# A change to a kernel

A Trainium2 kernel in raw Bass for eight cores. Each change is traced through the code before it is run; then its result is given, and at the end why.

## The inputs

From the reference program:

~~~python
D_MODEL = 2048
BATCH = 2
SEQ = 4096
DEPTH = 4
DEC_BATCH = 8
DEC_SEQ = 16
PAST_LEN = 4096
CHUNK = 64
CONV_DIM = D_MODEL // 4
CONV_WIDTH = 31
SWA_HEAD_DIM = 64
SWA_DIM = D_MODEL // 2
SWA_HEADS = SWA_DIM // SWA_HEAD_DIM
SWA_KV_HEADS = 2
SWA_GROUP = SWA_HEADS // SWA_KV_HEADS
SWA_KV_DIM = SWA_KV_HEADS * SWA_HEAD_DIM
WINDOW = 128
WIN_CHUNKS = WINDOW // CHUNK
MEM_TOKENS = 256
MEM_HEADS = 4
MEM_DIM = D_MODEL // 4
MEM_HEAD_DIM = MEM_DIM // MEM_HEADS
MIX_DIM = CONV_DIM + SWA_DIM + MEM_DIM
NUM_BUCKETS = 32
MAX_DISTANCE = 128
EPS = 1e-6
NEG_INF = -1e30
SWA_SCALE = SWA_HEAD_DIM ** -0.5
MEM_SCALE = MEM_HEAD_DIM ** -0.5
IN_SPLITS = (CONV_DIM, CONV_DIM, CONV_DIM, SWA_DIM, SWA_KV_DIM, SWA_KV_DIM, SWA_DIM, MEM_DIM, MEM_DIM)
IN_DIM = sum(IN_SPLITS)
def setup_inputs(seed: int = 0) -> dict:
    key = jax.random.key(seed)
    ks = jax.random.split(key, 24)
    f32 = jnp.float32
    n = lambda k, s: jax.random.normal(k, s, f32)
    n_win = min(WINDOW, PAST_LEN)
    return {
        "x_prompt": n(ks[0], (BATCH, SEQ, D_MODEL)),
        "x_sample": n(ks[1], (DEC_BATCH, DEC_SEQ, D_MODEL)),
        "mem_prompt": n(ks[2], (BATCH, MEM_TOKENS, D_MODEL)),
        "cache_swa_k": n(ks[3], (DEPTH, DEC_BATCH, n_win, SWA_KV_HEADS, SWA_HEAD_DIM)),
        "cache_swa_v": n(ks[4], (DEPTH, DEC_BATCH, n_win, SWA_KV_HEADS, SWA_HEAD_DIM)),
        "cache_conv": 0.5 * n(ks[5], (DEPTH, DEC_BATCH, CONV_WIDTH - 1, CONV_DIM)),
        "cache_mem_k": n(ks[6], (DEPTH, DEC_BATCH, MEM_TOKENS, MEM_HEADS, MEM_HEAD_DIM)),
        "cache_mem_v": n(ks[7], (DEPTH, DEC_BATCH, MEM_TOKENS, MEM_HEADS, MEM_HEAD_DIM)),
        "norm_g": 1.0 + 0.02 * n(ks[8], (DEPTH, D_MODEL)),
        "w_in": n(ks[9], (DEPTH, D_MODEL, IN_DIM)) * D_MODEL ** -0.5,
        "conv_w": n(ks[10], (DEPTH, CONV_WIDTH, CONV_DIM)) * CONV_WIDTH ** -0.5,
        "conv_b": 0.02 * n(ks[11], (DEPTH, CONV_DIM)),
        "conv_ln_g": 1.0 + 0.02 * n(ks[12], (DEPTH, CONV_DIM)),
        "conv_ln_b": 0.02 * n(ks[13], (DEPTH, CONV_DIM)),
        "w_pw": n(ks[14], (DEPTH, CONV_DIM, CONV_DIM)) * CONV_DIM ** -0.5,
        "b_pw": 0.02 * n(ks[15], (DEPTH, CONV_DIM)),
        "swa_sinks": n(ks[16], (DEPTH, SWA_HEADS)),
        "mem_norm_g": 1.0 + 0.02 * n(ks[17], (DEPTH, D_MODEL)),
        "w_mem_kv": n(ks[18], (DEPTH, D_MODEL, 2 * MEM_DIM)) * D_MODEL ** -0.5,
        "rel_bias": 0.5 * n(ks[19], (NUM_BUCKETS, SWA_HEADS)),
        "w_out": n(ks[20], (DEPTH, MIX_DIM, D_MODEL)) * MIX_DIM ** -0.5,
        "final_norm_g": 1.0 + 0.02 * n(ks[21], (D_MODEL,)),
    }
~~~

## The kernel

This version passes the check below. Parts that the changes do not touch are left out, as marked.

~~~python
import numpy as np
from contextlib import ExitStack
import concourse.bass as bass
import concourse.mybir as mybir
from concourse.bass_utils import run_bass_kernel_spmd
F32 = mybir.dt.float32
BF16 = mybir.dt.bfloat16
U8 = mybir.dt.uint8
ALU = mybir.AluOpType
AF = mybir.ActivationFunctionType
AX = mybir.AxisListType
L = 4
D = 2048
KC = 16
TW = 1536
TWS = TW + 16
NCH = 38
NPAR = 172
EPS = 1e-6
NEG = -1e30
NSLOT = 6
def prepare(x_prompt, x_sample, mem_prompt, cache_swa_k, cache_swa_v, cache_conv, cache_mem_k,
# ... lines 23 to 60 left out
    def pc(v, n):
        return np.asarray(v, np.float32).reshape(n, 128).T
# ... lines 63 to 75 left out
    def t5_np(rel):
        half, exact = 16, 8
        side = np.where(rel > 0, half, 0)
        n = np.abs(rel)
        nf = np.maximum(n, 1).astype(np.float32)
        large = exact + (np.log(nf / np.float32(exact)) / np.float32(np.log(128 / 8)) * np.float32(half - exact)).astype(np.int32)
        large = np.minimum(large, half - 1)
        return side + np.where(n < exact, n, large)
# ... lines 84 to 127 left out
def kernel(**inputs):
    in_maps = prepare(**inputs)
    nc = build_program()
    res = run_bass_kernel_spmd(nc, in_maps, core_ids=list(range(8)))
    return assemble(res.results)
# ... lines 133 to 159 left out
def main_start(l):
    return 128 * (l + 1)
def thirds(t0, parts):
    n = (TW - t0) // 64
    out = []
    for i in range(parts):
        k = n // parts + (1 if i < n % parts else 0)
        out.append((t0, 64 * k + (16 if i == parts - 1 else 0)))
        t0 += 64 * k
    return out
def main_tiles(l):
    return thirds(main_start(l), 3)
def key_tiles(l):
    return thirds(128 * l, 4 if l == 0 else 3)
def glu_tiles(l):
    t = main_tiles(l)
    if l == 0:
        return [(96, 512), (608, 480), (1088, 464)]
    return [(t[0][0] - 32, t[0][1] + 32)] + t[1:]
def value_groups(l):
    j = list(range(l, 12)) + ["s"]
    return [j[i:i + 4] for i in range(0, len(j), 4)]
def tiles_of(l, m):
    return glu_tiles(l) if m < 8 else main_tiles(l)
def kind_of(m):
    return "val" if m < 4 else "glu" if m < 8 else "gate" if m < 12 or 22 <= m < 30 or m >= 34 else "q" if m < 22 else "cq"
def gate_slot(m):
    return m - 8 if m < 12 else m - 18 if m < 30 else m - 22
def swa_items(l):
    return [(c, half) for c in range(2 * (l + 1), 24) for half in range(2)] + [("s", 0)]
def mem_items(l):
    return list(range(l + 1, 12)) + ["s"]
def unit(m, i):
    return ("in", m, i)
def out_units():
    return [(m, i) for m in range(12) for i in range(3)] + [(m, i) for i in range(3) for m in range(12, 16)]
def plan(l):
# ... lines 197 to 233 left out
    for u in range(12):
# ... lines 235 to 242 left out
        if u < nb:
            st.append(("mnrm", u))
        if i == 0 and c < 3:
            st.append(("dg", c + 1))
        if u < nb:
# ... lines 248 to 265 left out
PLAN = [(l,) + s for l in range(L) for s in plan(l)]
# ... lines 267 to 281 left out
def final_key(s):
    l, kind = s[0], s[1]
    return ("mv", l, 1) if kind == "mv" else (kind, l) + s[2:]
def ring_table():
    order, last = [], {}
    for n, s in enumerate(PLAN):
        for b in blocks_of(s):
            if b not in last:
                order.append(b)
            last[b] = n
    return order, {k: (i % NSLOT, i // NSLOT) for i, k in enumerate(order)}, last
def attention_numbers():
    no = {}
    for s in PLAN:
        if s[1] in ("qk", "mqk"):
            no[(s[1], s[0], s[2])] = len(no)
    return no
ATT = attention_numbers()
# ... lines 300 to 303 left out
    def take(key, bank):
        table[key] = (bank, held[bank])
        held[bank] += 1
    def rotate(key, name, banks):
        take(key, banks[rr[name] % len(banks)])
        rr[name] += 1
# ... lines 310 to 343 left out
def th_table():
    no, end = {}, []
    for s in PLAN:
        l, kind = s[0], s[1]
        if kind == "in" and kind_of(s[2]) == "glu":
            no[s] = len(end)
            end.append(("in", l, s[2] - 4, s[3]))
        elif kind == "in" and kind_of(s[2]) == "gate":
            no[s] = len(end)
            end.append(("in", l, s[2], s[3]))
# ... lines 354 to 358 left out
NORM_ORDER = list(range(12)) + ["s"]
def place(parts, limit):
    off, out = 0, {}
    for name, shape, dt in parts:
        nb = int(np.prod(shape[1:])) * (2 if dt == BF16 else 4)
        off = (off + 63) // 64 * 64
        out[name] = (off, nb, shape, dt)
        off += nb
    assert off <= limit, (off, limit)
    return out
RQ, RU, RD, RK, RP = 22784, 12416, 15872, 6208, 10240
PARTS = {
# ... lines 371 to 375 left out
    "u": place([("uT", [128, 4, TWS], BF16)], RU),
    "xo": place([("xo%d" % i, [128, 512], F32) for i in range(6)], RU),
    "xn1": place([("xn", [128, KC, 128], F32)], RU),
    "swa": place([("bias", [128, 8, 192], F32), ("bias_s", [128, 2, 144], F32), ("sx0", [128, 4, 193], F32),
# ... lines 380 to 391 left out
NXO = 6
NTH = 2
def build_program():
    nc = bass.Bass("TRN2", target_bir_lowering=False)
    with ExitStack() as es:
        build_body(nc, es)
    mybir.codegen_inst_isa_subclasses(nc)
    return nc
def build_body(nc, es):
    def din(name, shape):
        return nc.dram_tensor(name, list(shape), F32, kind="ExternalInput").ap()
    def dout(name, shape):
        return nc.dram_tensor(name, list(shape), F32, kind="ExternalOutput").ap()
# ... lines 405 to 415 left out
    xscr = nc.dram_tensor("xscr", [128, KC, TWS], F32).ap()
    def sb(name, shape, dt):
        return es.enter_context(nc.sbuf_tensor(name, list(shape), dt))
# ... lines 419 to 422 left out
    ru = sb("ru", [128, RU], U8)
# ... lines 424 to 457 left out
    psb = [es.enter_context(nc.psum_tensor("ps%d" % i, [128, 512], F32)) for i in range(8)]
    def carve(region, part, name):
        off, nb, shape, dt = PARTS[part][name]
        ap = region[:, off:off + nb].bitcast(dt)
        return ap.rearrange("p (a b) -> p a b", a=shape[1]) if len(shape) == 3 else ap
# ... lines 463 to 475 left out
    sqt = [carve(rp, "sqt", "sqt%d" % i) for i in range(2)]
    xo = [carve(ru, "xo", "xo%d" % i) for i in range(NXO)]
    xn = [carve(rd, "xn0", "xn"), carve(ru, "xn1", "xn"), carve(rp, "xn2", "xn")]
    sqn = carve(rd, "xn0", "sq")
# ... lines 480 to 491 left out
    def memnT(l):
        return memnT0 if l == 0 else memnT_later
    def mst(target, k):
        return mst_first[k % 2] if target == 0 else mst_later[k % 2]
    def acc(l):
        return acc_f if l + 1 == L else acc_l
    def xfin(m):
        return xf_lo[:, m, :] if m < 12 else xf_hi[:, m - 12, :]
    sem = lambda name: es.enter_context(nc.semaphore(name))
# ... lines 501 to 516 left out
    lnr_set = sem("lnr_set"); cen_set = sem("cen_set"); cvn_set = sem("cvn_set"); hpar_set = sem("hpar_set"); pw_done = sem("pw_done")
    xo_land = [sem("xo_land%d" % i) for i in range(NXO)]
    xo_st = [sem("xo_st%d" % i) for i in range(NXO)]
    xo_got = sem("xo_got"); sq_add = sem("sq_add"); rstd_set = sem("rstd_set"); h_scaled = sem("h_scaled")
    y_set = sem("y_set"); y_st = sem("y_st")
# ... lines 522 to 532 left out
    for s in PLAN:
        for k in [s] if s[1] == "in" and kind_of(s[2]) == "gate" else [s + (c,) for c in range(4)] if s[1] == "lnb" else []:
            th_count[k] = len(th_count) + 1
    def wait_full(e, key):
        b, k = bank[key]
        e.wait_ge(ps_full[b], k + 1)
        return psb[b]
    def wait_freed(e, key):
        b, k = bank[key]
        e.wait_ge(ps_free[b], k + 1)
    def freed(key):
        return ps_free[bank[key][0]]
    def scaled_tiles(l, upto):
        return 3 * (l - 1) + sum(1 for t0, n in key_tiles(l) if t0 < upto)
    def swa_first(l):
        return ATT[("qk", l, 0)]
    def swa_keys(l, a):
        c = swa_items(l)[a][0]
        t = c // 2
        return (t - 1, t, 0) if c % 2 == 0 else (t, t - 1, 64)
    def pv_wait(e, no):
        l, kind, a = ATT_ITEMS[no]
        if kind == "mqk":
            wait_full(e, ("mo", l, a))
        else:
            c, half = swa_items(l)[a]
            if c != "s" and half == 0:
                e.wait_ge(pv_half, half_no[(l, c)] + 1)
            else:
                wait_full(e, ("o", l, c))
    ATT_ITEMS = [(k[1], k[0], k[2]) for k in ATT]
    half_no = {k: i for i, k in enumerate((l, c) for l in range(L) for c in range(2 * (l + 1), 24))}
    exp_no = {no: i for i, no in enumerate(exp_order)}
    def exp_count(no):
        return exp_no[no] + 1
    with nc.Block() as block:
        @block.gpsimd
        def _(e):
            def fetch(n):
# ... lines 572 to 574 left out
                if n >= NSLOT:
                    old = ring_order[n - NSLOT]
                    if old[0] == "mv" and old[2] < 3:
                        e.wait_ge(mv_part, 3 * old[1] + old[2] + 1)
                    else:
# ... lines 580 to 583 left out
            def caches(l):
                e.dma_start(out=ksT[:, 0:128], in_=ckT_d[l]).then_inc(cache_land, 16)
                e.dma_start(out=cvb[:], in_=cv_d[l]).then_inc(cache_land, 16)
                e.dma_start(out=cmkb[:], in_=cmkT_d[l]).then_inc(cache_land, 16)
                e.dma_start(out=cmvb[:], in_=cmv_d[l]).then_inc(cache_land, 16)
                e.dma_start(out=wpw[:], in_=w_pw_d[l].rearrange("p (m f) -> p m f", m=4)).then_inc(cache_land, 16)
# ... lines 590 to 597 left out
            for i, s in enumerate(PLAN):
                l, kind = s[0], s[1]
                if kind == "out" and s[2] > 0:
                    m, t = s[2], s[3]
                    t0, n = main_tiles(l)[t]
# ... lines 603 to 606 left out
                        e.wait_ge(sq_add, add_no[(l, m - 1, t)] + 1)
                    e.tensor_tensor(out=acc(l)[:, a0:a0 + n], in0=acc(l)[:, a0:a0 + n], in1=sqt[r % 2][:, 0:n], op=ALU.add).then_inc(sq_add, 1)
                elif kind == "in" and s == (0, "in", 14, 2):
                    caches(0)
                elif kind == "pw" and s[2] == 2 and l + 1 < L:
                    wait_full(e, ("pw", l, 2, 3))
                    caches(l + 1)
                for n in after.get(i, ()):
                    fetch(n)
        @block.sync
        def _(e):
            e.dma_start(out=par[0][:], in_=params_d[0]).then_inc(par_land, 16)
            def load_norm(j):
                k = NORM_ORDER.index(j)
                if k >= 3:
                    e.wait_ge(norm_done, k - 2)
                if j == "s":
                    e.dma_start(out=xn[k % 3][:, :, 0:16], in_=xT_d[:, :, TW:TWS]).then_inc(xn_land[k % 3], 16)
                else:
                    e.dma_start(out=xn[k % 3], in_=xT_d[:, :, j * 128:(j + 1) * 128]).then_inc(xn_land[k % 3], 16)
            def load_mem(s):
                k = mst_no[s]
                q = s[2]
                if k >= 2:
                    p = mst_order[k - 2]
                    if p[1] == "msq":
                        e.wait_ge(msq_set, p[2] + 1)
                    else:
                        e.wait_ge(mem_set, 4 * p[3] + p[2] + 1)
                target = 0 if s[1] == "msq" else s[3]
                e.dma_start(out=mst(target, k), in_=memT_d[:, 4 * q:4 * q + 4, :]).then_inc(mst_land[k % 2], 16)
            def stored(l):
                for i in range(NXO):
                    n = sum(1 for k in range(len(xo_order)) if k % NXO == i and xo_order[k][0] < l)
                    if n:
                        e.wait_ge(xo_st[i], 16 * n)
            def load_xo(k):
                l, m, i = xo_order[k]
                t0, n = main_tiles(l)[i]
                if k >= NXO and xo_order[k - NXO][0] + 1 < L:
                    e.wait_ge(xo_st[k % NXO], 16 * (k // NXO))
                    e.wait_ge(xo_got, k - NXO + 1)
                elif k >= NXO:
                    wait_freed(e, ("out",) + xo_order[k - NXO])
                src = xT_d if l == 0 else xscr
                e.dma_start(out=xo[k % NXO][:, 0:n], in_=src[:, m, t0:t0 + n]).then_inc(xo_land[k % NXO], 16)
            load_norm(0)
            load_norm(1)
            load_norm(2)
            e.dma_start(out=snk[:], in_=sinks_d.rearrange("l p c -> p l c")).then_inc(const_land, 16)
            e.dma_start(out=fpar[:], in_=fparams_d).then_inc(const_land, 16)
            for j in NORM_ORDER[3:]:
                load_norm(j)
            for s in PLAN:
                l, kind = s[0], s[1]
                if kind in ("msq", "mem"):
                    if mst_no[s] == 0:
                        load_mem(mst_order[0])
                    if mst_no[s] + 1 < len(mst_order):
                        t = mst_order[mst_no[s] + 1]
                        if not (t[1] == "mem" and t[2] == 0 and t[3] > 0):
                            load_mem(t)
                elif kind == "mk" and s[2] == 0:
                    e.dma_start(out=cc32[:], in_=ccT_d[l]).then_inc(cc_land, 16)
                    e.dma_start(out=ocs_o[l][:, :, 0:14], in_=ccT_d[l][:, :, 16:30]).then_inc(cache_st, 16)
                    e.dma_start(out=oks_o[l][:, 0:112], in_=ckT_d[l][:, 16:128]).then_inc(cache_st, 16)
                    e.dma_start(out=ovs_o[l][0:112, :], in_=cv_d[l][16:128, :]).then_inc(cache_st, 16)
                    if l + 1 < L:
                        e.dma_start(out=par[(l + 1) % 2][:], in_=params_d[l + 1]).then_inc(par_land, 16)
                elif kind == "mv":
                    for h in range(4):
                        wait_freed(e, ("mk", l, h))
                        e.dma_start(out=omk_o[l][:, h, :], in_=kvs[h % 2][:, 0:256]).then_inc(kv_st[h % 2], 16)
                    for mt in range(2):
                        wait_freed(e, ("mv", l, mt))
                        e.dma_start(out=omv_o[l][:, mt, :], in_=kvs[mt][:, :]).then_inc(kv_st[mt], 16)
                    if l == 0:
                        e.wait_ge(norm_done, len(NORM_ORDER))
                    else:
                        e.wait_ge(h_scaled, 3 * l)
                    e.wait_ge(kvb_set, 6 * (l + 1))
                    e.wait_ge(kv_st[0], 48 * (l + 1))
                    e.wait_ge(kv_st[1], 48 * (l + 1))
                    e.dma_start(out=bias.rearrange("p a b -> p (a b)"), in_=bias_d).then_inc(bias_land, 16)
                    e.dma_start(out=bias_s.rearrange("p a b -> p (a b)"), in_=bias_s_d).then_inc(bias_land, 16)
                elif kind == "key" and s[2] == len(key_tiles(l)) - 1:
                    wait_freed(e, ("key", l, s[2]))
                    e.dma_start(out=okp_o[l], in_=k32[:, 0:128]).then_inc(key_st, 16)
                    e.dma_start(out=oks_o[l][:, 112:128], in_=k32[:, 128:144]).then_inc(key_st, 16)
                elif kind == "in" and s[2] == 14 and s[3] == 2:
                    wait_freed(e, ("vtok", l, len(value_groups(l)) - 1))
                    e.dma_start(out=ovp_o[l], in_=v32).then_inc(key_st, 16)
                    e.dma_start(out=ovs_o[l][112:128, :], in_=vs32[:]).then_inc(key_st, 16)
                elif kind == "conv" and s[2:] == (0, 1):
                    e.wait_ge(u_scaled, l + 1)
                    e.dma_start(out=ocp_o[l], in_=u32[:, :, 0:30]).then_inc(conv_st, 16)
                    e.dma_start(out=ocs_o[l][:, :, 14:30], in_=u32[:, :, 30:46]).then_inc(conv_st, 16)
                elif kind == "pw" and s[2] == 0:
                    wait_full(e, ("conv", l, 3, 2))
                    stored(l)
                    for k in range(48 * l, 48 * l + 5):
                        load_xo(k)
                elif kind == "out":
                    m, i = s[2], s[3]
                    k = xo_no[(l, m, i)]
                    t0, n = main_tiles(l)[i]
                    if l + 1 < L:
                        wait_freed(e, ("out", l, m, i))
                        e.dma_start(out=xscr[:, m, t0:t0 + n], in_=xo[k % NXO][:, 0:n]).then_inc(xo_st[k % NXO], 16)
                    if k + 5 < 48 * (l + 1):
                        load_xo(k + 5)
                    if k == 48 * l + 2 and l + 1 < L:
                        e.wait_ge(ln_out, 12 * (l + 1))
                        load_mem((l, "mem", 0, l + 1))
                elif kind == "y":
                    m = s[2]
                    e.wait_ge(y_set, m + 2)
                    e.dma_start(out=yT_o[:, m, :], in_=xfin(m)).then_inc(y_st, 16)
                    if m == 0:
                        e.dma_start(out=ysT_o, in_=xsf).then_inc(y_st, 16)
            e.wait_ge(y_st, 16 * (KC + 1))
            e.wait_ge(kv_st[0], 48 * L)
            e.wait_ge(kv_st[1], 48 * L)
            e.wait_ge(conv_st, 32 * L)
            e.wait_ge(key_st, 64 * L)
            e.wait_ge(cache_st, 48 * L)
            stored(L - 1)
        @block.tensor
        def _(e):
            def begin(key):
                b, k = bank[key]
                if k:
                    e.wait_ge(ps_free[b], k)
                return psb[b]
            def full(key):
                return ps_full[bank[key][0]]
            def weights(b):
                s, k = slot[b]
                e.wait_ge(w_land[s], 16 * (k + 1))
                return ring[s]
            e.wait_ge(ones_set, 1)
            e.wait_ge(cast_land, 32)
            for s in PLAN:
                l, kind = s[0], s[1]
                if kind == "norm":
                    j = s[2]
                    n = 16 if j == "s" else 128
                    e.wait_ge(norm_sq, NORM_ORDER.index(j) + 1)
                    ps = begin(("norm", l, j))
                    for c in range(KC):
                        mm = e.matmul(ps[:, 0:n], lhsT=onesD[:], rhs=sqn[:, c, 0:n], start=(c == 0), stop=(c == KC - 1))
                    mm.then_inc(full(("norm", l, j)), 1)
                elif kind == "msq":
                    q = s[2]
                    e.wait_ge(msq_set, q + 1)
                    if q == 0:
                        begin(("msq", l))
                    ps = psb[bank[("msq", l)][0]]
                    for c in range(4):
                        mm = e.matmul(ps[:, 0:256], lhsT=onesD[:], rhs=sqm[:, c, :], start=(q == 0 and c == 0), stop=(q == 3 and c == 3))
                    if q == 3:
                        mm.then_inc(full(("msq", l)), 1)
                    else:
                        mm.then_inc(msq_mm, 1)
                elif kind == "mk":
                    w = weights(("mk", l, s[2]))
                    e.wait_ge(mem_set, 4 * (l + 1))
                    ps = begin(("mk", l, s[2]))
                    for kc in range(KC):
                        mm = e.matmul(ps[:, 0:256], lhsT=w[:, kc * 128:(kc + 1) * 128], rhs=memnT(l)[:, kc, :], start=(kc == 0), stop=(kc == KC - 1))
                    mm.then_inc(full(("mk", l, s[2])), 1)
                elif kind == "mv":
                    ps = [begin(("mv", l, mt)) for mt in range(2)]
                    for b in range(4):
                        w = weights(("mv", l, b))
                        for k in range(4):
                            kc = 4 * b + k
                            for mt in range(2):
                                mm = e.matmul(ps[mt][:, :], lhsT=memnT(l)[:, kc, mt * 128:(mt + 1) * 128], rhs=w[:, k * 512:(k + 1) * 512],
                                              start=(kc == 0), stop=(kc == KC - 1))
                                if kc == KC - 1:
                                    mm.then_inc(full(("mv", l, mt)), 1)
                        if b < 3:
                            mm.then_inc(mv_part, 1)
                elif kind == "key":
                    i = s[2]
                    t0, n = key_tiles(l)[i]
                    w = weights(("in", l, 12))
                    if l == 0:
                        e.wait_ge(norm_done, min((t0 + n + 127) // 128, 13))
                    else:
                        e.wait_ge(h_scaled, scaled_tiles(l, t0 + n))
                    ps = begin(("key", l, i))
                    for kc in range(KC):
                        mm = e.matmul(ps[:, 0:n], lhsT=w[:, kc * 128:(kc + 1) * 128], rhs=hT[:, kc, t0:t0 + n], start=(kc == 0), stop=(kc == KC - 1))
                    mm.then_inc(full(("key", l, i)), 1)
                elif kind == "vtok":
                    g = value_groups(l)[s[2]]
                    w = weights(("in", l, 13))
                    if l == 0:
                        e.wait_ge(norm_done, 13 if g[-1] == "s" else g[-1] + 1)
                    else:
                        e.wait_ge(h_scaled, scaled_tiles(l, TWS if g[-1] == "s" else 128 * g[-1] + 128))
                    ps = begin(("vtok", l, s[2]))
                    for x, j in enumerate(g):
                        t0, n = (TW, 16) if j == "s" else (128 * j, 128)
                        for kc in range(KC):
                            mm = e.matmul(ps[0:n, x * 128:(x + 1) * 128], lhsT=hT[:, kc, t0:t0 + n], rhs=w[:, kc * 128:(kc + 1) * 128],
                                          start=(kc == 0), stop=(kc == KC - 1))
                    mm.then_inc(full(("vtok", l, s[2])), 1)
                elif kind == "in":
# ... lines 818 to 938 left out
                elif kind == "conv":
                    c, i = s[2], s[3]
                    t0, n = main_tiles(l)[i]
                    if c == 0 and i == 0:
                        wait_freed(e, ("in", l, 3, 2))
                    if i == 0:
# ... lines 945 to 969 left out
                elif kind == "pw":
                    i = s[2]
                    n = main_tiles(l)[i][1]
                    e.wait_ge(ln_out, 12 * l + 4 * i + 4)
                    if l == 0 and i == 0:
                        e.wait_ge(cache_land, 80)
                    for m in range(4):
# ... lines 977 to 980 left out
                elif kind == "out":
                    m, i = s[2], s[3]
                    t0, n = main_tiles(l)[i]
                    w = weights(("wo", l, m))
                    if m == 0 and i == 0:
                        wait_freed(e, ("o", l, "s"))
                        wait_freed(e, ("mo", l, len(mem_items(l)) - 1))
                    ps = begin(("out", l, m, i))
                    for x, kc in enumerate(list(range(4, KC)) + list(range(4))):
                        if kc == 0 and m == 0:
                            e.wait_ge(pw_done, 12 * l + 4 * i + 4)
                        mm = e.matmul(ps[:, 0:n], lhsT=w[:, kc * 128:(kc + 1) * 128], rhs=gy[:, kc, t0 - 128:t0 - 128 + n], start=(x == 0), stop=(x == KC - 1))
                    mm.then_inc(full(("out", l, m, i)), 1)
                elif kind in ("rstd", "fin"):
                    i = s[2]
                    p = l - 1 if kind == "rstd" and i == 2 else l
                    t0, n = main_tiles(p)[i]
                    a0 = t0 - main_start(p)
# ... lines 999 to 1002 left out
        def _(e):
            def th_buffer(no):
                if no >= NTH:
                    old = th_end[no - NTH]
                    if old[0] == "ln":
                        e.wait_ge(ln_out, 12 * old[1] + 4 * old[2] + old[3] + 1)
                    else:
                        wait_freed(e, old)
                return th[no % NTH]
            for s in PLAN:
                l, kind = s[0], s[1]
                P_ = par[l % 2]
# ... lines 1015 to 1069 left out
                elif kind == "vtok":
# ... lines 1071 to 1073 left out
                    whole = [j for j in g if j != "s"]
                    if l > 0 and g[-1] == "s":
                        e.wait_ge(key_st, 64 * l)
                    if 11 in whole:
# ... lines 1078 to 1088 left out
                elif kind == "in":
# ... lines 1090 to 1105 left out
                    elif what == "glu":
                        x = th_buffer(th_no[s])
                        ps = wait_full(e, key)
                        e.activation(out=x[:, 0:n], in_=ps[:, 0:n], func=AF.Tanh, scale=0.5).then_inc(freed(key), 1)
                        if m == 4 and i == 0:
                            e.wait_ge(cc_land, 16 * (l + 1))
                            e.activation(out=usT[:, :, 0:30], in_=cc32[:, :, :], func=AF.Copy, scale=2.0).then_inc(us_old, 1)
# ... lines 1113 to 1128 left out
                        wait_freed(e, ("qk", l, s[2], kv))
                        if c == "s":
                            mm = e.activation(out=pb[no % 3][:, kv, 0:145], in_=sx[s[2] % 2][:, kv, 0:145], func=AF.Exp, scale=-1.0,
                                              bias=nm[no % 2][:, kv:kv + 1], accum_out=den[no % 2][:, kv:kv + 1])
                        else:
                            for p in range(2):
                                x = kv * 2 + p
                                mm = e.activation(out=pb[no % 3][:, x, 0:193], in_=sx[s[2] % 2][:, x, 0:193], func=AF.Exp, scale=-1.0,
                                                  bias=nm[no % 2][:, x:x + 1], accum_out=den[no % 2][:, x:x + 1])
                    mm.then_inc(p_exp, 1)
                elif kind in ("tp", "mtp"):
                    a = s[2]
                    no = ATT[("qk" if kind == "tp" else "mqk", l, a)]
                    key = ("t", no)
                    ps = wait_full(e, key)[:, :].bitcast(BF16)
                    if no >= 2:
                        pv_wait(e, no - 2)
                    x = pt[no % 2]
                    if kind == "mtp":
                        n = 16 if mem_items(l)[a] == "s" else 128
                        e.activation(out=x[:, 0:8 * n], in_=ps[:, 0:8 * n], func=AF.Copy).then_inc(freed(key), 1)
                    elif swa_items(l)[a][0] == "s":
                        e.activation(out=x[:, 0:256], in_=ps[:, 0:256], func=AF.Copy)
                        e.activation(out=x[0:16, 512:768], in_=ps[0:16, 512:768], func=AF.Copy).then_inc(freed(key), 1)
                    else:
                        o = swa_keys(l, a)[2]
                        e.activation(out=x[:, 0:512], in_=ps[:, 0:512], func=AF.Copy)
                        e.activation(out=x[o:o + 64, 512:1024], in_=ps[o:o + 64, 512:1024], func=AF.Copy).then_inc(freed(key), 1)
                elif kind == "mqk":
                    no = ATT[("mqk", l, s[2])]
                    n = 16 if mem_items(l)[s[2]] == "s" else 128
                    if no >= 3:
                        wait_full(e, ("t", no - 3))
                    if no >= 2:
                        e.wait_ge(p_nrm, no - 1)
                    for hp in range(2):
                        key = ("mqk", l, s[2], hp)
                        ps = wait_full(e, key)
                        e.wait_ge(nm_set, 2 * mem_no[(l, s[2])] + hp + 1)
                        for h in (2 * hp, 2 * hp + 1):
                            mm = e.activation(out=pb[no % 3][0:n, h, :], in_=ps[0:n, (h % 2) * 256:(h % 2) * 256 + 256], func=AF.Exp,
                                              bias=nm[no % 2][0:n, h:h + 1], accum_out=den[no % 2][0:n, h:h + 1])
                        mm.then_inc(freed(key), 1)
                elif kind == "conv":
                    c, i = s[2], s[3]
                    t0, n = main_tiles(l)[i]
                    key = ("conv", l, c, i)
                    ps = wait_full(e, key)
                    e.activation(out=cvo[:, c, t0 - 128:t0 - 128 + n], in_=ps[:, 0:n], func=AF.Identity, bias=P_[:, 32 + c:33 + c], scale=0.5).then_inc(freed(key), 1)
                elif kind == "lna":
                    i = s[2]
                    t0, n = main_tiles(l)[i]
                    wait_freed(e, ("conv", l, 3, i))
                    if i > 0:
                        wait_full(e, ("sq", l, i - 1))
                    e.activation(out=sqb[:, :, 0:n], in_=cvo[:, :, t0 - 128:t0 - 128 + n], func=AF.Square).then_inc(sqb_set, 1)
                    ps = wait_full(e, ("mean", l, i))
                    e.activation(out=mean[i % 2][:, 0:n], in_=ps[:, 0:n], func=AF.Copy).then_inc(freed(("mean", l, i)), 1)
                elif kind == "lnb":
                    i = s[2]
                    t0, n = main_tiles(l)[i]
                    wait_freed(e, ("sq", l, i))
                    e.activation(out=var[:, 0:n], in_=var[:, 0:n], func=AF.Ln).then_inc(lnv_set, 1)
                    e.wait_ge(lnv_set, 3 * l + i + 1)
                    e.activation(out=var[:, 0:n], in_=var[:, 0:n], func=AF.Exp, scale=-0.5).then_inc(lnr_set, 1)
                    e.wait_ge(hpar_set, l + 1)
                    e.wait_ge(cvn_set, 3 * l + i + 1)
                    for c in range(4):
                        x = th_buffer(th_no[s + (c,)])
                        z = cvo[:, c, t0 - 128:t0 - 128 + n]
                        e.activation(out=x[:, 0:n], in_=z, func=AF.Tanh, scale=hpar[:, c:c + 1], bias=hpar[:, 4 + c:5 + c])
                        e.activation(out=z, in_=z, func=AF.Identity, scale=P_[:, 36 + c:37 + c], bias=P_[:, 40 + c:41 + c]).then_inc(th_set, 1)
                elif kind == "pw":
                    i = s[2]
                    n = main_tiles(l)[i][1]
                    for m in range(4):
                        key = ("pw", l, i, m)
                        k = 12 * l + 4 * i + m
                        ps = wait_full(e, key)
                        if k >= 2:
                            e.wait_ge(pw_done, k - 1)
                        e.activation(out=sqt[k % 2][:, 0:n], in_=ps[:, 0:n], func=AF.Identity, scale=0.25, bias=hpar[:, 8 + m:9 + m]).then_inc(freed(key), 1)
                elif kind == "out":
                    m, i = s[2], s[3]
                    t0, n = main_tiles(l)[i]
                    a0 = t0 - main_start(l)
                    key = ("out", l, m, i)
                    k = xo_no[(l, m, i)]
                    wait_freed(e, key)
                    if l + 1 < L:
                        x = xo[k % NXO]
                        e.wait_ge(par_land, 16 * (l + 2))
                        e.activation(out=hT[:, m, t0:t0 + n], in_=x[:, 0:n], func=AF.Copy, scale=par[(l + 1) % 2][:, m:m + 1])
                    if m > 0:
                        r = add_no[(l, m, i)]
                        if r >= 2:
                            e.wait_ge(sq_add, r - 1)
                    dst = acc(l)[:, a0:a0 + n] if m == 0 else sqt[r % 2][:, 0:n]
                    if l + 1 < L:
                        e.activation(out=dst, in_=x[:, 0:n], func=AF.Square).then_inc(xo_got, 1)
                    else:
                        np_ = n - 16 if i == 2 else n
                        mm = e.activation(out=dst[:, 0:np_], in_=xfin(m)[:, t0 - 512:t0 - 512 + np_], func=AF.Square)
                        if i == 2:
                            mm = e.activation(out=dst[:, np_:n], in_=xsf[:, m, :], func=AF.Square)
                        mm.then_inc(xo_got, 1)
                elif kind in ("rstd", "fin"):
                    i = s[2]
                    p = l - 1 if kind == "rstd" and i == 2 else l
                    t0, n = main_tiles(p)[i]
                    a0 = t0 - main_start(p)
                    key = (kind, l, i)
                    ps = wait_full(e, key)
                    e.activation(out=rst[:, a0:a0 + n], in_=ps[:, 0:n], func=AF.Ln, bias=EPS).then_inc(freed(key), 1)
                    wait_freed(e, key)
                    e.activation(out=rst[:, a0:a0 + n], in_=rst[:, a0:a0 + n], func=AF.Exp, scale=-0.5).then_inc(rstd_set, 1)
        @block.vector
        def _(e):
            e.memset(onesr[:], 1.0)
            e.memset(onesdiv[:], 1.0 / 512)
            e.memset(onesD[:], 1.0 / 2048)
            e.memset(onesD32[:], 1.0 / 2048).then_inc(ones_set, 1)
            e.wait_ge(const_land, 32)
            e.tensor_scalar(out=nsink[:], in0=snk[:], scalar1=-1.0, scalar2=None, op0=ALU.mult).then_inc(nsink_set, 1)
            e.wait_ge(nsink_set, 1)
            for s in PLAN:
                l, kind = s[0], s[1]
                P_ = par[l % 2]
                if kind == "norm":
                    j = s[2]
                    k = NORM_ORDER.index(j)
                    t0, n = (TW, 16) if j == "s" else (128 * j, 128)
                    e.wait_ge(par_land, 16)
                    e.wait_ge(xn_land[k % 3], 16 * (k // 3 + 1))
                    e.wait_ge(norm_rs, k + 1)
                    for c in range(KC):
                        mm = e.scalar_tensor_tensor(out=hT[:, c, t0:t0 + n], in0=xn[k % 3][:, c, 0:n], scalar=P_[:, c:c + 1], in1=rs[:, 0:n], op0=ALU.mult, op1=ALU.mult)
                    mm.then_inc(norm_done, 1)
                elif kind == "mem":
                    q, target, k = s[2], s[3], mst_no[s]
                    e.wait_ge(par_land, 16 * (target + 1))
                    e.wait_ge(mst_land[k % 2], 16 * (k // 2 + 1))
                    e.wait_ge(memr_set, 1)
                    for c in range(4):
                        mm = e.scalar_tensor_tensor(out=memnT(target)[:, 4 * q + c, :], in0=mst(target, k)[:, c, :], scalar=par[target % 2][:, 16 + 4 * q + c:17 + 4 * q + c],
                                                    in1=memr[:], op0=ALU.mult, op1=ALU.mult)
                    mm.then_inc(mem_set, 1)
                elif kind == "mk":
                    h = s[2]
                    wait_freed(e, ("mk", l, h))
                    e.tensor_copy(out=mkT[:, h, :], in_=kvs[h % 2][:, 0:256]).then_inc(kvb_set, 1)
                elif kind == "mv":
                    for mt in range(2):
                        wait_freed(e, ("mv", l, mt))
                        e.tensor_copy(out=mvb[:, mt, :], in_=kvs[mt][:, :]).then_inc(kvb_set, 1)
                    e.wait_ge(par_land, 16 * (l + 1))
                    e.tensor_scalar(out=hpar[:], in0=P_[:, 36:48], scalar1=0.5, scalar2=None, op0=ALU.mult).then_inc(hpar_set, 1)
                elif kind == "in":
                    m, i = s[2], s[3]
                    t0, n = tiles_of(l, m)[i]
                    key = ("in", l, m, i)
                    what = kind_of(m)
                    if what == "val":
                        g = (l, "in", m + 4, i)
                        x = th[th_no[g] % NTH]
                        wait_freed(e, ("in", l, m + 4, i))
                        ps = wait_full(e, key)
                        if i == 2:
                            if m == 0:
                                e.wait_ge(key_st, 64 * (l + 1))
                            e.scalar_tensor_tensor(out=u2[:, m, :], in0=x[:, n - 46:n], scalar=1.0, in1=ps[:, n - 46:n], op0=ALU.add, op1=ALU.mult).then_inc(u_set, 1)
                        e.scalar_tensor_tensor(out=uT[:, m, t0:t0 + n], in0=x[:, 0:n], scalar=1.0, in1=ps[:, 0:n], op0=ALU.add, op1=ALU.mult).then_inc(freed(key), 1)
                        if m == 3 and i == 2:
                            e.wait_ge(u_set, 4 * l + 4)
                            e.tensor_scalar(out=u32[:], in0=u2[:], scalar1=0.5, scalar2=None, op0=ALU.mult).then_inc(u_scaled, 1)
                            e.tensor_copy(out=usT[:, :, 30:46], in_=u2[:, :, 30:46]).then_inc(us_new, 1)
                    elif what == "gate":
                        x = th[th_no[s] % NTH]
                        e.wait_ge(th_set, th_count[s])
                        ps = wait_full(e, key)
                        e.scalar_tensor_tensor(out=gy[:, gate_slot(m), t0 - 128:t0 - 128 + n], in0=x[:, 0:n], scalar=1.0, in1=ps[:, 0:n],
                                               op0=ALU.add, op1=ALU.mult).then_inc(freed(key), 1)
                elif kind == "qk":
                    no = ATT[("qk", l, s[2])]
                    c, half = swa_items(l)[s[2]]
                    x = sx[s[2] % 2]
                    if s[2] >= 2:
                        e.wait_ge(p_exp, exp_count(no - 2))
                    if s[2] == 0:
                        e.wait_ge(bias_land, 32 * (l + 1))
                        for h in range(2):
                            mm = e.tensor_copy(out=sx[h][:, :, 192:193], in_=nsink[:, l, 4 * h:4 * h + 4].unsqueeze(2))
                        mm.then_inc(sink_col, 1)
                    if c == "s":
                        e.tensor_copy(out=x[:, 0:2, 144:145], in_=nsink[:, l, 8:10].unsqueeze(2)).then_inc(sink_col, 1)
                    for kv in range(2):
                        key = ("qk", l, s[2], kv)
                        ps = wait_full(e, key)
                        if c == "s":
                            e.tensor_tensor_reduce(out=x[:, kv, 0:144], in0=ps[:, 0:144], in1=bias_s[:, kv, :], scale=-1.0, scalar=nsink[:, l, 8 + kv:9 + kv],
                                                   op0=ALU.add, op1=ALU.min, accum_out=nm[no % 2][:, kv:kv + 1]).then_inc(freed(key), 1)
                        else:
                            for p in range(2):
                                y = half * 4 + kv * 2 + p
                                mm = e.tensor_tensor_reduce(out=x[:, kv * 2 + p, 0:192], in0=ps[:, p * 256:p * 256 + 192], in1=bias[:, y, :], scale=-1.0,
                                                            scalar=nsink[:, l, y:y + 1], op0=ALU.add, op1=ALU.min,
                                                            accum_out=nm[no % 2][:, kv * 2 + p:kv * 2 + p + 1])
                            mm.then_inc(freed(key), 1)
                elif kind == "nrm":
                    no = ATT[("qk", l, s[2])]
                    c = swa_items(l)[s[2]][0]
                    k, w = (2, 144) if c == "s" else (4, 192)
                    e.wait_ge(p_exp, exp_count(no))
                    e.reciprocal(out=rden[no % 2][:, 0:k], in_=den[no % 2][:, 0:k]).then_inc(r_set, 1)
                    e.wait_ge(r_set, no + 1)
                    for x in range(k):
                        p = pb[no % 3][:, x, 0:w]
                        mm = e.tensor_scalar(out=p, in0=p, scalar1=rden[no % 2][:, x:x + 1], scalar2=0.5, op0=ALU.mult, op1=ALU.mult)
                    mm.then_inc(p_nrm, 1)
                elif kind == "pv":
                    c, half = swa_items(l)[s[2]]
                    if c == "s" or half == 1:
                        key = ("o", l, c)
                        if s[2] == 1:
                            wait_freed(e, ("in", l, 29, 2))
                        ps = wait_full(e, key)
                        t, n = (1408, 16) if c == "s" else (64 * c - 128, 64)
                        gd = gy[:, 4:12, t:t + n]
                        e.tensor_tensor(out=gd, in0=ps[:, 0:8 * n].rearrange("p (g i) -> p g i", g=8), in1=gd, op=ALU.mult).then_inc(freed(key), 1)
                elif kind == "mqk":
                    no = ATT[("mqk", l, s[2])]
                    n = 16 if mem_items(l)[s[2]] == "s" else 128
                    for hp in range(2):
                        ps = wait_full(e, ("mqk", l, s[2], hp))
                        e.tensor_reduce(out=nm[no % 2][0:n, 2 * hp:2 * hp + 2], in_=ps[0:n, :].rearrange("p (h m) -> p h m", h=2), axis=AX.X, op=ALU.max,
                                        negate=True).then_inc(nm_set, 1)
                elif kind == "mnrm":
                    no = ATT[("mqk", l, s[2])]
                    n = 16 if mem_items(l)[s[2]] == "s" else 128
                    wait_freed(e, ("mqk", l, s[2], 0))
                    wait_freed(e, ("mqk", l, s[2], 1))
                    e.reciprocal(out=rden[no % 2][0:n, :], in_=den[no % 2][0:n, :]).then_inc(r_set, 1)
                    e.wait_ge(r_set, no + 1)
                    for h in range(4):
                        p = pb[no % 3][0:n, h, :]
                        mm = e.tensor_scalar(out=p, in0=p, scalar1=rden[no % 2][0:n, h:h + 1], scalar2=0.5, op0=ALU.mult, op1=ALU.mult)
                    mm.then_inc(p_nrm, 1)
                elif kind == "mpv":
                    key = ("mo", l, s[2])
                    j = mem_items(l)[s[2]]
                    t, n = (1408, 16) if j == "s" else (128 * j - 128, 128)
                    if s[2] == 0:
                        wait_freed(e, ("in", l, 37, 2))
                    ps = wait_full(e, key)
                    gd = gy[:, 12:16, t:t + n]
                    e.tensor_tensor(out=gd, in0=ps[:, 0:4 * n].rearrange("p (h i) -> p h i", h=4), in1=gd, op=ALU.mult).then_inc(freed(key), 1)
                elif kind == "dg":
                    c = s[2]
                    if c == 0:
                        e.wait_ge(p_exp, exp_count(ATT[("qk", l, len(swa_items(l)) - 1)]))
                        e.wait_ge(par_land, 16 * (l + 1))
                        e.wait_ge(cast_land, 32)
                    if c >= 2:
                        wait_full(e, ("conv", l, c - 2, 2))
                    e.tensor_tensor(out=dgs[c % 2], in0=identb[:].unsqueeze(1).to_broadcast([128, 31, 128]),
                                    in1=P_[:, 48 + c * 31:48 + (c + 1) * 31].unsqueeze(2).to_broadcast([128, 31, 128]), op=ALU.mult).then_inc(dg_set, 1)
                elif kind == "lna":
                    i = s[2]
# ... lines 1397 to 1435 left out
                elif kind == "out":
# ... lines 1437 to 1439 left out
                    key = ("out", l, m, i)
                    x = xo[k % NXO]
                    ps = wait_full(e, key)
                    e.wait_ge(xo_land[k % NXO], 16 * (k // NXO + 1))
                    if l + 1 < L:
                        e.tensor_tensor(out=x[:, 0:n], in0=ps[:, 0:n], in1=x[:, 0:n], op=ALU.add).then_inc(freed(key), 1)
# ... lines 1446 to 1470 left out
~~~

## The check

Each version is built for the chip and then run in the instruction-level simulator with its race detector on. The run must end, and the outputs must be finite and agree with the reference within bounds. A version can fail by a data race, a semaphore race, a deadlock, NaN or inf, wrong values, a read of memory that it has not written, or a refusal by the build. The simulator fills memory that was never written with NaN and refuses most reads of bytes that still belong to an earlier tile.

## Change 1, to the kernel above

~~~diff
--- before.py
+++ after.py
@@ -704,17 +704,14 @@
                 elif kind == "pw" and s[2] == 0:
                     wait_full(e, ("conv", l, 3, 2))
                     stored(l)
-                    for k in range(48 * l, 48 * l + 5):
+                    for k in range(48 * l, 48 * l + 4):
                         load_xo(k)
                 elif kind == "out":
                     m, i = s[2], s[3]
                     k = xo_no[(l, m, i)]
                     t0, n = main_tiles(l)[i]
-                    if l + 1 < L:
-                        wait_freed(e, ("out", l, m, i))
-                        e.dma_start(out=xscr[:, m, t0:t0 + n], in_=xo[k % NXO][:, 0:n]).then_inc(xo_st[k % NXO], 16)
-                    if k + 5 < 48 * (l + 1):
-                        load_xo(k + 5)
+                    if k + 4 < 48 * (l + 1):
+                        load_xo(k + 4)
                     if k == 48 * l + 2 and l + 1 < L:
                         e.wait_ge(ln_out, 12 * (l + 1))
                         load_mem((l, "mem", 0, l + 1))
@@ -1226,6 +1223,7 @@
                     dst = acc(l)[:, a0:a0 + n] if m == 0 else sqt[r % 2][:, 0:n]
                     if l + 1 < L:
                         e.activation(out=dst, in_=x[:, 0:n], func=AF.Square).then_inc(xo_got, 1)
+                        e.dma_start(out=xscr[:, m, t0:t0 + n], in_=x[:, 0:n]).then_inc(xo_st[k % NXO], 16)
                     else:
                         np_ = n - 16 if i == 2 else n
                         mm = e.activation(out=dst[:, 0:np_], in_=xfin(m)[:, t0 - 512:t0 - 512 + np_], func=AF.Square)
~~~

### Trace

1. The diff, in order.
 - Sync, `pw` with `s[2] == 0`: the opening loads of `xo` go from five (48l..48l+4) to four.
 - Sync, `out`: the `wait_freed(e, ("out", l, m, i))` and the store `xo -> xscr` go; the lookahead changes from `k + 5` to `k + 4`.
 - Scalar, `out`, `l + 1 < L`: the store is issued after the Square, incrementing `xo_st[k % NXO]` by 16.
 - No buffer, shape or semaphore is new.

2. Are all 48 loads per layer still issued once? At `pw` 48l..48l+3 go out. Step k=48l loads 48l+4, and the last with `k + 4 < 48 * (l + 1)` is k=48l+43, loading 48l+47. That makes 4+44=48, in rising order, so `16 * (k // NXO + 1)` on `xo_land` still counts correctly.

3. Is x complete when the ACT store reads it? Vector writes x in the add, with `.then_inc(freed(key), 1)`. ACT runs `wait_freed(e, key)` before its Copy and Square, so the DMA is issued behind that wait. Its only on-chip operand is x, read; Copy and Square also only read x. The DMA needs nothing from the Square's completion, which matters since issue order would not give it. `x[:, 0:n]` is the old `xo[k % NXO][:, 0:n]`, and `m, t0, n` are computed identically on ACT. ACT is a legal DMA issuer, the operands are SBUF and DRAM of one dtype, no cast.

4. Can a load overwrite an `xo` slot still being stored or squared? `load_xo(k)` for k >= 6 waits `xo_st[k % NXO] >= 16 * (k // NXO)` and `xo_got >= k - NXO + 1`. Load 6 (sync step 2) needs `xo_st[0]` at 16 and `xo_got` at 1: store 0 landed and Square 0 done. Load 27 needs `xo_st[3]` at 64 (stores 3, 9, 15, 21) and `xo_got` at 22. Load 144, layer 3, needs `xo_st[0]` at 384 = 16·24. Store k+6 can only follow load k+6, which waited for store k, so two stores never share one semaphore in flight. The Trainium skill's DMA page warns of exactly that sharing. Closed by the `xo_st` wait.

5. Does the last layer lose anything? Its store was already conditional on `l + 1 < L`. From k=150 `wait_freed(e, ("out",) + xo_order[k - NXO])` covers the vector read of the slot. The final `stored(L - 1)` still waits for 24 stores per slot.

6. DRAM: load of (m,i) in layer l precedes the store of the same bytes, since vector waits `xo_land` before the add. Other tiles of the layer are disjoint. Next layer's tiles have other edges, but `stored(l)` waits all earlier stores before the first load. Both are count waits and do not depend on the issuing queue.

7. Can sync and ACT block each other? Sync step k waits for store k-2; that store needs vector's add k-2 and load k-2, issued at sync step k-6. ACT out k needs vector k, which needs load k, issued at step k-4. Indices strictly fall, no cycle. ACT never waits for its own store in the printed lines.

8. What else leaned on the removed wait? At k=48l+2 the `load_mem` used to follow out item (0,2). It now follows load 48l+6, hence item 48l, plus the kept `e.wait_ge(ln_out, 12 * (l + 1))` and load_mem's own `mem_set` wait. `wait_full(e, ("conv", l, 3, 2))` covers the diagonals. The region of `mst_later` is in left-out lines, so overlap with `pw` data cannot be checked. At next layer's `mk`, `par[(l + 1) % 2]` is overwritten; sync has passed the `xo_got` waits to about item 41 of the previous layer, after ACT's `lnb` reads of that buffer.

9. `uT` shares `ru` with `xo`. Layer l's value units overwrite it while the last six stores of layer l-1 may fly. Does the queue change matter? The printed value branch has no `xo_st` wait; a wait may sit in left-out lines (vector `rstd`, PE `in`). The skill says a queue gives no completion order, so the sync queue gave none either; a count on `xo_st` works from either queue. This place stays partly open: only an ordering derived from later sync DMAs would be lost.

10. Forecast: counts, reuse and DRAM order close on printed waits, and no cycle forms. The riskiest new access is the ACT store's read of x, closed by `wait_freed(e, key)` before and `xo_st` in `load_xo` after. The remaining doubt is a data race in `ru` or at `mst_later`. A pass is expected.

Verdict before the run: it passes the check (chance of passing: 77 in 100).

### Result

The version failed with a data race.

~~~text
RaceCondition: Single-core race (core 0)
WRITE(ru) without proper synchronization with prior op READ(ru) that updates xo_st0 to 128, but this WRITE only waited on xo_st0 >= 112. The prior op is SDMA packets on HWDGE queue of Activation (qActDynamicHW) engines 0,1,2,3,4,5,6,7,8,9,10,11,12,13,14,15 (#42 on engine 0).
Prior Instruction I-23783 : ACT DMACopy out=[dt.float32@xscr_set+22368:[[24832, 128], [1, 448]]] in=[dt.float32@ru_set:[[3104, 128], [1, 448]]] queue=qActDynamicHW mode=Copy oob_is_err=True cce_op=AluOpType.bypass single_packet=False ant_dge_precooked=True  update:S[xo_st0]+=16
Current Instruction I-29323 : DVE TensorScalarPtr out=[dt.bfloat16@ru_set+224:[[6208, 128], [1, 480]]] in=[dt.float32@th0_set:[[512, 128], [1, 480]], 1, dt.float32@ps0_set:[[512, 128], [1, 480]]] op0=AluOpType.add reverse0=False op1=AluOpType.mult reverse1=False apply_transpose=False is_tensor_scalar_addr=False is_scalar_tensor_tensor=True is_tensor_tensor_scan=False negate_second_output=False  update:S[ps_free0]++1
~~~

## Trying a fix

The prior read is the ACT store of layer 0, m=14, i=1: xscr offset 22368 = 14*1552+640. It is k=42, slot 0, and raises xo_st0 to 128. The current write is vector's uT of layer 1, m=0, starting at 256-32=224. Its 112 comes through load 42, which waited for store 36. Step 9 located this pair but left it open. On the sync queue, a later load's write followed the store's read in each ring, so waiting for such a load could likely cover it. The move to ACT's queue lost that order, and no printed wait replaces it. Vector needs all six stores' counts before its first uT write: 48/6=8 stores per slot and layer, so 128*l. Waiting there protects every later layer and all six slots.

~~~diff
--- before.py
+++ after.py
@@ -1290,4 +1290,7 @@
                         g = (l, "in", m + 4, i)
                         x = th[th_no[g] % NTH]
+                        if l > 0 and m == 0 and i == 0:
+                            for q in range(NXO):
+                                e.wait_ge(xo_st[q], 16 * (48 // NXO) * l)
                         wait_freed(e, ("in", l, m + 4, i))
                         ps = wait_full(e, key)
~~~

Vector now waits for 128*l on every xo_st before layer l's uT can replace xo, including 128 on xo_st0 in layer 1. The stores were issued in earlier layers, so no cycle forms, and this layer's increments follow vector's wait through its adds. The risk is another ru writer in left-out lines, a first value unit other than m=0, i=0, or another order that the sync store supplied. The reported write being the first found favours this place. Chance of passing: 85 in 100.

The patched version passed the check.

The run confirms that one wait per slot, before vector's first `uT` write of layers 1 to 3, clears the report and leaves no other; the patched version was not run on a chip. The patch cures the fault and keeps the stores on ACT's queue. It gives up the overlap of the last stores' landing with that write.

## Why change 1 failed

The Trainium skill's DMA page, section "Two DMAs through the same engine are not ordered", gives the rule that decides the case: within one queue of one engine, a later descriptor's completion shows that an earlier one has finished reading, though not writing.

In the passing kernel sync issued store 42 and then `load_xo(k + 5)`, load 47, on the same queue, both over 128 partitions and so on all 16 engines. Vector waits for load 47 in `xo_land`. After the change store 42 is on ACT's queue and load 47 on sync's, so they share no ring and the load's completion says nothing of the store's read. In the passing kernel stores 43 to 47 were issued after that load, and the printed lines do not settle which later wait covered them.

On a chip. Nothing orders the two accesses there either; an overtaken store would put `uT` bytes into `xscr`. How likely that is: not run.

The trace in hindsight. Step 9 reached the place and asked the right question, but answered it wrongly, though it left the place partly open: "The skill says a queue gives no completion order, so the sync queue gave none either". Only the reads of the store had to be over, since the later access overwrites the store's source. The DMA page denies order for writes but grants it for reads on one engine's queue. The step's closing remark, that only an ordering from later sync DMAs would be lost, was the fault itself and was not pursued.

Step 4 closed reuse by `load_xo`, but the last six stores of a layer, 42 to 47 in layer 0, have no such load before `uT` is written. Its counts are right. Step 10 repeats the gap: it calls the store's read of `x` closed by "`xo_st` in `load_xo` after", which does not hold for these six stores. The `mst_later` doubt in step 8 is not a shown fault; the patched version has the same code there and passed.

To carry over. When a DMA that reads SBUF moves to another issuing engine's queue, look for a later DMA on the old queue whose awaited completion had shown that the read was over, and check the last uses of each slot before the region gets another name.
